# A change to a kernel

A Trainium2 kernel in Tile. Each change is traced through the code before it is run; then its result is given, and at the end why.

## The inputs

From the reference program:

~~~python
D_MODEL = 1024
BATCH = 1
SEQ = 512
DEPTH = 2
GRID_W = 64
CTX_LEN = 256
HEAD_DIM = 64
CONV_W = 512
CONV_K = 31
NA_HEADS = 8
NA_W = NA_HEADS * HEAD_DIM
NA_KH_MAX = 8
NA_KW = 16
NA_QCW = 16
NA_KCW = 32
NA_NCB = GRID_W // NA_QCW
GQA_Q_HEADS = 8
GQA_KV_HEADS = 2
GQA_Q_W = GQA_Q_HEADS * HEAD_DIM
GQA_KV_W = GQA_KV_HEADS * HEAD_DIM
Q_BLOCK = 128
N_BRANCH = 3
FFN_HIDDEN = ((8 * D_MODEL + 767) // 768) * 256
ROPE_THETA = 10000.0
EPS = 1e-6
NEG = -1e30
IN_SPLITS = (2 * CONV_W, NA_W, NA_W, NA_W, GQA_Q_W, GQA_KV_W, GQA_KV_W, N_BRANCH * D_MODEL)
IN_WIDTH = sum(IN_SPLITS)
kernel_name = "hybrid_conv_natten_gqa_diffusion_trunk"
_drawn_inputs = setup_inputs
def setup_inputs(seed: int = 0) -> dict:
    key = jax.random.key(seed)
    ks = jax.random.split(key, 23)
    L, D = DEPTH, D_MODEL
    def nrm(k, shape, s):
        return jax.random.normal(k, shape, jnp.float32) * s
    return {
        "x": nrm(ks[0], (BATCH, SEQ, D), 1.0),
        "c": nrm(ks[1], (BATCH, D), 1.0),
        "ctx": nrm(ks[2], (BATCH, CTX_LEN, D), 1.0),
        "c_ctx": nrm(ks[3], (D,), 1.0),
        "w_mod": nrm(ks[4], (L, D, 6 * D), 0.5 * D ** -0.5),
        "b_mod": nrm(ks[5], (L, 6 * D), 0.01),
        "norm1_g": 1.0 + nrm(ks[6], (L, D), 0.05),
        "norm2_g": 1.0 + nrm(ks[7], (L, D), 0.05),
        "w_in": nrm(ks[8], (L, D, IN_WIDTH), D ** -0.5),
        "conv_w": nrm(ks[9], (L, CONV_K, CONV_W), CONV_K ** -0.5),
        "conv_b": nrm(ks[10], (L, CONV_W), 0.01),
        "conv_ln_g": 1.0 + nrm(ks[11], (L, CONV_W), 0.05),
        "conv_ln_b": nrm(ks[12], (L, CONV_W), 0.01),
        "w_conv_out": nrm(ks[13], (L, CONV_W, D), CONV_W ** -0.5),
        "na_rpb": nrm(ks[14], (L, NA_HEADS, 2 * NA_KH_MAX - 1, 2 * NA_KW - 1), 0.1),
        "w_na_out": nrm(ks[15], (L, NA_W, D), NA_W ** -0.5),
        "q_norm_g": 1.0 + nrm(ks[16], (L, HEAD_DIM), 0.05),
        "k_norm_g": 1.0 + nrm(ks[17], (L, HEAD_DIM), 0.05),
        "w_gqa_out": nrm(ks[18], (L, GQA_Q_W, D), GQA_Q_W ** -0.5),
        "w_out": nrm(ks[19], (L, D, D), D ** -0.5),
        "w_ffn_in": nrm(ks[20], (L, D, 2 * FFN_HIDDEN), D ** -0.5),
        "w_ffn_out": nrm(ks[21], (L, FFN_HIDDEN, D), FFN_HIDDEN ** -0.5),
        "final_g": 1.0 + nrm(ks[22], (D,), 0.05),
    }
def setup_inputs(seed=0):
    import zlib
    import numpy as np
    out = dict(_drawn_inputs(seed))
    spreads = {}
    factors = {'b_mod': 4.298,
     'norm1_g': 6.256,
     'conv_b': 8.0,
     'conv_ln_g': 6.424,
     'conv_ln_b': 8.0,
     'na_rpb': 8.0,
     'q_norm_g': 8.0,
     'k_norm_g': 8.0}
    for name, (base, spread) in spreads.items():
        noise = np.random.default_rng([zlib.crc32(name.encode()), seed]).standard_normal(out[name].shape)
        drawn = base * np.exp(spread * noise) if base else spread * noise
        out[name] = __import__('jax').numpy.asarray(drawn.astype(out[name].dtype))
    for name, factor in factors.items():
        out[name] = (out[name] * factor).astype(out[name].dtype)
    return out
~~~

## The kernel

This version passes the check below. Parts that the changes do not touch are left out, as marked.

~~~python
from contextlib import ExitStack
import concourse.bass as bass
import concourse.tile as tile
from concourse import mybir
from concourse._compat import with_exitstack
from concourse.masks import make_identity
F32 = mybir.dt.float32
F32R = mybir.dt.float32r
AF = mybir.ActivationFunctionType
ALU = mybir.AluOpType
AX = mybir.AxisListType
PSUM = bass.MemoryType.PSUM
DRAM = bass.MemoryType.DRAM
PE = mybir.EngineType.PE
SP = mybir.EngineType.SP
P = 128
DEPTH = 2
D = 1024
KT = D // P
SEQ = 512
CTX = 256
TOK = SEQ + CTX
EPS = 1e-6
NEG = -1e30
NPRE = 3
SKEW = 3
NHID = 22
HID_CHUNKS = ((0, 8), (8, 7), (15, 7))
TAPS = 31
PAD = 15
TUNE = dict(nu=31, hid=14, ahead=0, ps=(3, 2, 2, 1), rb=2, pre=(10, 10, 15, 15), ub=6, mp=False, bgp=1.2, gp=(4, 4, 4, 4), wb=3)
V_N1, V_N2, V_CB, V_LG, V_LB, V_CW, V_BM = 0, 8, 16, 20, 24, 28, 152
V_LAYER = 200
V_FINAL = DEPTH * V_LAYER
NVEC = V_FINAL + 8
def f32(ap):
    return ap.bitcast(F32)
@with_exitstack
def trunk(es: ExitStack, tc: tile.TileContext, xin, cvec, vecs, gq, rope, wmod_s, wmod_r, w_in, w_gqa,
          rpb, w_br, w_out, w_fi, w_fo, out):
    nc = tc.nc
    act, dve, pool, pe, dma = nc.scalar, nc.vector, nc.gpsimd, nc.tensor, nc.sync
    cp = es.enter_context(tc.tile_pool(name="const", bufs=1))
    mp = es.enter_context(tc.tile_pool(name="main", bufs=1))
    dp = es.enter_context(tc.tile_pool(name="spill", bufs=1, space=DRAM))
    pp = es.enter_context(tc.tile_pool(name="psum", bufs=1, space=PSUM))
    NU = TUNE["nu"]
    def unit(name, dt=F32):
        return mp.tile([P, TOK], dt, tag="u", bufs=NU, name=name)
    def wide(name, dt=F32):
        return mp.tile([P, 816], dt, tag="U", bufs=6, name=name)
    def small(name, n):
        return mp.tile([P, n], F32, tag="sm%d" % n, bufs=8, name=name)
    PS_BUFS = dict(zip(("mm", "s", "t", "o"), TUNE["ps"]))
    def psum(tag, name):
        return pp.tile([P, 512], F32, tag=tag, bufs=PS_BUFS[tag], name=name)
    turn = [0]
    def psum_any(name):
        turn[0] += 1
        return psum(("mm", "s", "mm", "s", "s")[turn[0] % 5], name)
    ident = cp.tile([P, P], F32, name="ident")
    make_identity(nc, ident)
    ones = cp.tile([P, P], F32, name="ones")
    dve.memset(ones, 1.0)
    mhalf = cp.tile([P, 24], F32, name="mhalf")
    dve.memset(mhalf, -0.5)
    cT = cp.tile([P, KT, 2], F32, name="cT")
    dma.dma_start(cT, cvec)
    vec = cp.tile([P, NVEC], F32, name="vec")
    dma.dma_start(vec, vecs)
    cs = cp.tile([P, KT, 2], F32, name="cs")
    cth = cp.tile([P, KT, 2], F32, name="cth")
    act.activation(cth, cT, AF.Tanh, scale=0.5)
    dve.tensor_scalar(cth, cth, 0.5, 0.5, ALU.mult, ALU.add)
    dve.tensor_mul(cs, cth, cT)
    cs4 = cp.tile([P, KT, 4], F32R, name="cs4")
    dve.tensor_copy(cs4[:, :, 0:2], cs)
    dve.tensor_sub(cs4[:, :, 2:4], cs, f32(cs4[:, :, 0:2]))
    sel = cp.tile([4, 2], F32, name="sel")
    dve.tensor_add(sel, ident[0:4, 0:2], ident[0:4, 2:4])
    mods = [cp.tile([P, 48, 2], F32, name="mods%d" % l) for l in range(DEPTH)]
    scl1 = [cp.tile([P, KT, 2], F32, name="scl1_%d" % l) for l in range(DEPTH)]
    scl2 = [cp.tile([P, KT, 2], F32, name="scl2_%d" % l) for l in range(DEPTH)]
    hlb = cp.tile([P, DEPTH * 4], F32, name="hlb")
    for l in range(DEPTH):
        dve.tensor_scalar(hlb[:, l * 4:l * 4 + 4], vec[:, l * V_LAYER + V_LB:l * V_LAYER + V_LB + 4],
                          0.5, None, ALU.mult)
    xd = dp.tile([KT, P, TOK], F32, name="xd")
    gd = [dp.tile([24, P, TOK], F32, name="gd%d" % l) for l in range(DEPTH)]
    od = [dp.tile([8, P, TOK], F32, name="od%d" % l) for l in range(DEPTH)]
    def lv(l, off, n=1):
        b = l * V_LAYER + off
        return vec[:, b:b + n]
    last_lo = [None]
    start_dma = [None]
    def load_w(src, n):
        raw = mp.tile([P, 1024], F32, tag="wraw", bufs=TUNE["rb"], name="wraw")
        with tc.issue_after(start_dma[0]):
            dma.dma_start(raw[:, :n], src)
        hi = mp.tile([P, 1024], F32R, tag="whi", bufs=TUNE["wb"], name="whi")
        lo = mp.tile([P, 1024], F32R, tag="wlo", bufs=TUNE["wb"], name="wlo")
        act.copy(hi[:, :n], raw[:, :n])
        last_lo[0] = dve.tensor_sub(lo[:, :n], raw[:, :n], f32(hi[:, :n])).ins
        return hi, lo
    def load_wk(src, k):
        hi, lo = load_w(src, k * P)
        return (hi[:, :k * P].rearrange("p (k f) -> p k f", k=k),
                lo[:, :k * P].rearrange("p (k f) -> p k f", k=k))
    def group_steps(ps, wk, ah, al, c0, c1):
        n = len(ah)
        i = 0
        for k in range(n):
            for w, a in ((wk[0], ah), (wk[0], al), (wk[1], ah)):
                pe.matmul(ps[:, :c1 - c0], w[:, k, :], a[k][:, c0:c1], start=i == 0, stop=i == 3 * n - 1)
                i += 1
            yield 3 * (c1 - c0)
    def drain(steps):
        for _ in steps:
            pass
    def group(*args):
        drain(group_steps(*args))
    def mods_start(sp, blk):
        ps = psum(("mm", "s", "mm", "s")[blk], "mps")
        for kk in range(KT // 2):
            raw = sp.tile([P, 1024], F32, tag="sraw", bufs=4, name="sraw")
            start_dma[0] = dma.dma_start(raw, wmod_s[blk, kk]).ins
            hi = sp.tile([P, 1024], F32R, tag="shi", bufs=3, name="shi")
            lo = sp.tile([P, 1024], F32R, tag="slo", bufs=3, name="slo")
            act.copy(hi, raw)
            dve.tensor_sub(lo, raw, f32(hi))
            for i in range(2):
                k = kk * 2 + i
                for j, w in enumerate((hi, lo)):
                    pe.matmul(ps[0:4, :], cs4[:, k, :], w[:, i * 512:i * 512 + 512],
                              start=k + j == 0, stop=k + j == KT)
        row = sp.tile([4, 512], F32, tag="srow", bufs=2, name="srow")
        act.copy(row, ps[0:4, :])
        po = psum("t", "mpo")
        for i in range(4):
            pe.matmul(po[:, 2 * i:2 * i + 2], row[:, i * P:i * P + P], sel, start=True, stop=True)
        f0 = blk * 4
        dve.tensor_tensor(mods[0][:, f0:f0 + 4, :], po[:, 0:8].rearrange("p (i v) -> p i v", v=2),
                          lv(0, V_BM + f0, 4).unsqueeze(2).broadcast_to([P, 4, 2]), ALU.add)
    def mods_rest(rp, l, blk, nv=2, on_pool=False):
        st = {}
        def piece(k):
            raw = rp.tile([P, 512], F32, tag="mraw", bufs=2, name="mraw")
            dma.dma_start(raw, wmod_r[l, blk, k])
            if k == 0:
                st["a"] = mp.tile([P, 2, 512], F32, tag="macc", bufs=1, name="macc")
            a = st["a"]
            for v in range(nv):
                c = cs[:, k, v:v + 1]
                if on_pool:
                    if k == 0:
                        pool.tensor_scalar(a[:, v, :], raw, c, 1.0, ALU.mult, ALU.mult)
                    else:
                        t = rp.tile([P, 512], F32, tag="mtmp", bufs=1, name="mtmp")
                        pool.tensor_scalar(t, raw, c, 1.0, ALU.mult, ALU.mult)
                        pool.tensor_add(a[:, v, :], a[:, v, :], t)
                elif k == 0:
                    dve.tensor_scalar(a[:, v, :], raw, c, None, ALU.mult)
                else:
                    dve.scalar_tensor_tensor(a[:, v, :], raw, c, a[:, v, :], ALU.mult, ALU.add)
        def fin():
            ps = psum("t", "mps")
            a = st["a"]
            for i in range(4):
                for v in range(nv):
                    c = i * 2 + v
                    pe.matmul(ps[:, c:c + 1], a[:, v, i * P:(i + 1) * P], ones[:, 0:1], start=True, stop=True)
            f0 = blk * 4
            dve.tensor_tensor(mods[l][:, f0:f0 + 4, 0:nv],
                              ps[:, 0:8].rearrange("p (i v) -> p i v", v=2)[:, :, 0:nv],
                              lv(l, V_BM + f0, 4).unsqueeze(2).broadcast_to([P, 4, nv]), ALU.add)
        return [lambda k=k: piece(k) for k in range(KT)] + [None, None, fin]
    def make_scale(dst, l, goff, m0, nv=2):
        for v in range(nv):
            dve.scalar_tensor_tensor(dst[:, :, v], mods[l][:, m0:m0 + 8, v], 1.0, lv(l, goff, 8),
                                     ALU.add, ALU.mult)
    def make_scale_part(f):
        for v in range(2):
            dve.scalar_tensor_tensor(scl1[0][:, f:f + 4, v], mods[0][:, 8 + f:12 + f, v], 1.0,
                                     lv(0, V_N1 + f, 4), ALU.add, ALU.mult)
    def col_power(acc, offs, scale, name):
        n = len(offs)
        ps = psum("t", "ss")
        for j, o in enumerate(offs):
            pe.matmul(ps[:, j:j + 1], acc[:, o:o + P], ones[:, 0:1], start=True, stop=True)
        v = small(name + "v", 24)
        dve.tensor_scalar(v[:, :n], ps[:, :n], scale, EPS, ALU.mult, ALU.add)
        r = small(name + "r", 24)
        pool.tensor_tensor(r[:, :n], v[:, :n], mhalf[:, :n], ALU.pow)
        return r
    def bcast_diag(r, n):
        dg = unit("dg")
        dve.tensor_tensor(dg[:, :n * P].rearrange("p (n t) -> p n t", t=P),
                          ident.unsqueeze(1).broadcast_to([P, n, P]),
                          r[:, :n].unsqueeze(2).broadcast_to([P, n, P]), ALU.mult)
        return dg
    def bcast_mm(dg, n, tag, name):
        res = []
        for c0 in range(0, n * P, 512):
            c1 = min(c0 + 512, n * P)
            ps = psum(tag, name)
            pe.matmul(ps[:, :c1 - c0], ones, dg[:, c0:c1], start=True, stop=True)
            res.append((ps, c0, c1))
        return res
    def bcast_cols(r, n, tag, name):
        return bcast_mm(bcast_diag(r, n), n, tag, name)
    def square_acc(xt, acc, f, c0, c1):
        if f == 0:
            act.activation(acc[:, c0:c1], xt[:, c0:c1], AF.Square)
        else:
            sq = unit("sq")
            act.activation(sq[:, c0:c1], xt[:, c0:c1], AF.Square)
            dve.tensor_add(acc[:, c0:c1], acc[:, c0:c1], sq[:, c0:c1])
    def norm_mod(xts, acc, segs, l, scl, m0, H=None, r=None):
        lo_c, hi_c = segs[0][0], segs[-1][1]
        n = (hi_c - lo_c) // P
        if r is None:
            r = col_power(acc, [lo_c + j * P for j in range(n)], 1.0 / D, "n")
        bc = bcast_cols(r, n, "s", "nbc")
        if H is None:
            H = [], []
        for k in range(KT):
            t = unit("nt")
            if len(H[0]) <= k:
                H[0].append(unit("hh", F32R))
                H[1].append(unit("hl", F32R))
            h, lo = H[0][k], H[1][k]
            for c0, c1, v in segs:
                ps, b0 = [(q, lo_c + q0) for q, q0, q1 in bc if lo_c + q0 <= c0 < lo_c + q1][0]
                dve.scalar_tensor_tensor(t[:, c0:c1], xts[k][:, c0:c1], scl[:, k, v:v + 1],
                                         ps[:, c0 - b0:c1 - b0], ALU.mult, ALU.mult)
                sh = mods[l][:, m0 + k, v:v + 1]
                act.activation(h[:, c0:c1], t[:, c0:c1], AF.Identity, bias=sh)
                dve.scalar_tensor_tensor(lo[:, c0:c1], t[:, c0:c1], sh, f32(h[:, c0:c1]), ALU.add, ALU.subtract)
        return H
    def ranges(T):
        return [(c0, min(c0 + 512, T)) for c0 in range(0, T, 512)]
    def skewed(segs, T, skew=True):
        if not skew:
            return [(f, q, None) for f in range(KT) for q in segs]
        whole = segs if segs[0][2] != segs[1][2] else [(0, T, 0)]
        res = [(f, q, None) for f in range(KT - SKEW) for q in whole]
        return res + [(f, q, q if f == KT - 1 else None) for q in segs for f in range(KT - SKEW, KT)]
    BOTH = [(0, SEQ, 0), (SEQ, TOK, 1)]
    xts = []
    acc = unit("acc")
    with tc.tile_pool(name="start", bufs=1) as sp, tc.manual_schedule(engines={PE, SP}):
        for f in range(KT):
            xt = unit("x0")
            dma.dma_start(xt, xin[f])
            square_acc(xt, acc, f, 0, TOK)
            xts.append(xt)
        mods_start(sp, 0)
        start_r = col_power(acc, [j * P for j in range(TOK // P)], 1.0 / D, "n")
        mods_start(sp, 2)
        make_scale_part(0)
        mods_start(sp, 1)
        mods_start(sp, 3)
        make_scale_part(4)
    H = None
    for l in range(DEPTH):
        last = l == DEPTH - 1
        TQ = SEQ if last else TOK
        NTQ = TQ // P
        segs = [(0, 256, 0), (256, SEQ, 0)] if last else BOTH
        bg = []
        def bg_step(n):
            with tc.issue_after(last_lo[0]):
                while n > 0 and bg:
                    b = bg.pop(0)
                    if b is None:
                        return
                    b()
                    n -= 1
        def bg_all():
            while bg:
                bg_step(len(bg))
        if l == 0:
            H = norm_mod(xts, acc, BOTH, l, scl1[l], 0, r=start_r)
        hh, hl = H
        mrg = {}
        def load_branch(sl):
            yield 0
            h, lo, o = unit("aoh", F32R), unit("aol", F32R), unit("aor")
            dma.dma_start(o[:, :TQ], od[l][sl - 4, :, :TQ])
            act.copy(h[:, :TQ], o[:, :TQ])
            dve.tensor_sub(lo[:, :TQ], o[:, :TQ], f32(h[:, :TQ]))
            mrg["o", sl] = (h, lo)
        def branch(f, b):
            fp, fi = f // 2, f % 2
            if fi == 0 or ("w", fp, b) not in mrg:
                mrg["w", fp, b] = load_wk(w_br[l, b, fp], 8)
            w = mrg["w", fp, b]
            if b == 0:
                mrg["y", f] = unit("ys")
            y = mrg["y", f]
            tg = unit("tg")
            dma.dma_start(tg[:, :TQ], gd[l][b * 8 + f, :, :TQ])
            wk = (w[0][:, fi * 4:fi * 4 + 4, :], w[1][:, fi * 4:fi * 4 + 4, :])
            src = [mrg["o", b * 4 + k] for k in range(4)]
            for c0, c1 in ranges(TQ):
                ps = psum_any("br")
                yield from group_steps(ps, wk, [q[0] for q in src], [q[1] for q in src], c0, c1)
                if b == 0:
                    dve.scalar_tensor_tensor(y[:, c0:c1], tg[:, c0:c1], 1.0, ps[:, :c1 - c0], ALU.add, ALU.mult)
                else:
                    dve.scalar_tensor_tensor(tg[:, c0:c1], tg[:, c0:c1], 1.0, ps[:, :c1 - c0], ALU.add, ALU.mult)
                    pool.tensor_add(y[:, c0:c1], y[:, c0:c1], tg[:, c0:c1])
        with tc.tile_pool(name="att%d" % l, bufs=1) as ap:
            gt = ap.tile([P, 4, 64], F32, tag="gt", bufs=1, name="gt")
            dma.dma_start(gt, gq[l])
            rraw = unit("rraw")
            dma.dma_start(rraw, rope)
            rr = rraw.rearrange("p (t z d) -> p t z d", t=6, z=2)
            tabs = []
            for i, sc in ((0, 0.125), (2, 1.0)):
                tb = unit("rtab")
                tv = tb.rearrange("p (t z d) -> p t z d", t=6, z=2)
                for z in range(2):
                    g = gt[:, i + z, :].unsqueeze(1).broadcast_to([P, 6, 64])
                    dve.scalar_tensor_tensor(tv[:, :, z, :], rr[:, :, z, :], sc, g, ALU.mult, ALU.mult)
                tabs.append(tv)
            def rope_norm(raw, tok0, ntok, nh, tab):
                n = ntok * nh
                sq = unit("rsq")
                act.activation(sq[:, :n * 64], raw[:, :n * 64], AF.Square)
                ss = small("rss", 24)
                dve.tensor_reduce(ss[:, :n], sq[:, :n * 64].rearrange("p (n d) -> p n d", d=64), AX.X, ALU.add)
                dve.tensor_scalar(ss[:, :n], ss[:, :n], 1.0 / 64, EPS, ALU.mult, ALU.add)
                r = small("rr", 24)
                pool.tensor_tensor(r[:, :n], ss[:, :n], mhalf[:, :n], ALU.pow)
                rv = raw.rearrange("p (n d) -> p n d", d=64)
                dve.tensor_tensor(rv, rv, r[:, :n].unsqueeze(2).broadcast_to([P, n, 64]), ALU.mult)
                r4 = raw.rearrange("p (t h d) -> p t h d", t=ntok, h=nh)
                tb = unit("rtb")
                t4 = tb[:, :n * 64].rearrange("p (t h d) -> p t h d", t=ntok, h=nh)
# ... lines 341 to 355 left out
                if nlat:
                    w = nlat * nh * 64
                    dve.tensor_add(raw[:, :w], raw[:, :w], tb[:, :w])
            FIRST = ("mm", "s", "s", "mm", "s")
            def load_gqa(ch):
                return [load_w(w_gqa[l, ch, i], 1024) for i in range(2)]
            def gqa_steps(ps, w2, t):
                i = 0
                for k in range(KT):
                    wh, wl = w2[k // 4]
                    o = (k % 4) * 256
                    for a, w in ((hh, wh), (hh, wl), (hl, wh)):
                        pe.matmul(ps[:, :256], a[k][:, t * P:(t + 1) * P], w[:, o:o + 256],
                                  start=i == 0, stop=i == 3 * KT - 1)
                        i += 1
                    yield 3 * 256
            def split2(ps, hi, lo, c0, c1, scale=None):
                n = c1 - c0
                if scale is None:
                    act.copy(hi[:, c0:c1], ps[:, :n])
                    dve.tensor_sub(lo[:, c0:c1], ps[:, :n], f32(hi[:, c0:c1]))
                else:
                    act.activation(hi[:, c0:c1], ps[:, :n], AF.Copy, scale=scale)
                    dve.scalar_tensor_tensor(lo[:, c0:c1], ps[:, :n], scale, f32(hi[:, c0:c1]),
                                             ALU.mult, ALU.subtract)
            def stack_q(hi, lo, T):
                res = []
                for h in range(2):
                    q = unit("qs", F32R)
                    dma.dma_start(f32(q)[0:64, :T], f32(hi)[h * 64:h * 64 + 64, :T])
                    dma.dma_start(f32(q)[64:128, :T], f32(lo)[h * 64:h * 64 + 64, :T])
                    res.append(q)
                return res
            def stack_k(hi, lo):
                res = []
                for h in range(2):
                    pr = []
                    for src in (hi, lo):
                        k = unit("ks", F32R)
                        dma.dma_start(f32(k)[0:64], f32(src)[h * 64:h * 64 + 64])
                        dma.dma_start(f32(k)[64:128], f32(src)[h * 64:h * 64 + 64])
                        pr.append(k)
                    res.append(pr)
                return res
            def transpose_pair(src, T, tag):
                hi = unit("th", F32R)
                lo = unit("tl", F32R)
                for c0, c1 in ranges(T):
                    ps = psum(tag, "tp")
                    for t in range(c0 // P, c1 // P):
                        pe.transpose(ps[:, t * P - c0:t * P - c0 + P], src(t), ident)
                    split2(ps, hi, lo, c0, c1)
                return hi, lo
            w2 = load_gqa(2)
            kraw = unit("kraw")
            gv = [unit("gv", F32R).rearrange("p (t h z d) -> p t h z d", t=3, h=2, z=2) for _ in range(2)]
            for t in range(6):
                ps = psum(FIRST[t % 5], "gq")
                drain(gqa_steps(ps, w2, t))
                act.copy(kraw[:, t * P:(t + 1) * P], ps[:, 0:P])
                vps = ps[:, P:2 * P].rearrange("p (h d) -> p h d", h=2)
                act.copy(gv[t // 3][:, t % 3, :, 0, :], vps)
                dve.tensor_tensor(gv[t // 3][:, t % 3, :, 1, :], vps, f32(gv[t // 3][:, t % 3, :, 0, :]),
                                  ALU.subtract)
            rope_norm(kraw, 0, 6, 2, tabs[1])
            gk = []
            def turn_k():
                gk.extend(stack_k(*transpose_pair(lambda t: kraw[:, t * P:(t + 1) * P], TOK, "s")))
            gq_st = {}
            plan = []
            def next_w():
                while len(plan) > 0 and len(ready) < 2:
                    ready.append(plan.pop(0)())
                return ready.pop(0)
            ready = []
            def gqa_q_chunk(ch):
                steps = []
                def tok(t):
                    if t == 0:
                        gq_st["w"] = load_gqa(ch) if ch == 0 else next_w()
                        gq_st["raw"] = [unit("qraw") for _ in range(2)]
                    ps = psum(FIRST[t % 5] if ch == 0 else "mm", "gq")
                    yield from gqa_steps(ps, gq_st["w"], t)
                    act.copy(gq_st["raw"][t // 3][:, (t % 3) * 256:(t % 3) * 256 + 256], ps[:, :256])
                def fin():
                    raw = gq_st["raw"]
                    if NTQ == 4:
                        rope_norm(raw[0], 0, 3, 4, tabs[0])
                        rope_norm_q1(raw[1])
                    else:
                        for i in range(2):
                            rope_norm(raw[i], 3 * i, 3, 4, tabs[0])
                def turn_pair(pr):
                    yield 0
                    raw = gq_st["raw"]
                    hi, lo = transpose_pair(
                        lambda t: raw[t // 3][:, (t % 3) * 256 + pr * P:(t % 3) * 256 + pr * P + P], TQ,
                        "s" if ch == 0 else "mm")
                    gq_st[ch * 2 + pr] = stack_q(hi, lo, TQ)
                def rope_norm_q1(raw1):
                    rope_norm(raw1[:, 0:256], 3, 1, 4, tabs[0])
                def tok_fin(t):
                    yield from tok(t)
                    if t == NTQ - 1:
                        fin()
# ... lines 461 to 465 left out
            UW = TQ + 2 * PAD + (0 if last else PAD)
            YW = UW - 2 * PAD
            utiles, ytiles = [], []
            def utile(name):
                return wide(name)[:, :UW]
            def conv_taps(j, t):
                if t == 0:
                    ytiles.append(utile("y"))
                u, y = utiles[j], ytiles[j]
                w = lv(l, V_CW + j * TAPS + t)
                if t == 0:
                    dve.tensor_scalar(y[:, :YW], u[:, 0:YW], w, lv(l, V_CB + j), ALU.mult, ALU.add)
                else:
                    dve.scalar_tensor_tensor(y[:, :YW], u[:, t:t + YW], w, y[:, :YW], ALU.mult, ALU.add)
            def glu(j):
# ... lines 481 to 487 left out
                for c0, c1 in ranges(TQ):
                    ps = psum("mm", "ga")
                    group(ps, wk, hh, hl, c0, c1)
                    act.activation(sg[:, c0:c1], ps[:, :c1 - c0], AF.Tanh, scale=0.5)
                    dve.tensor_scalar(sg[:, c0:c1], sg[:, c0:c1], 0.5, 0.5, ALU.mult, ALU.add)
                wk = load_wk(w_in[l, j], KT)
                for c0, c1 in ranges(TQ):
                    ps = psum("mm", "va")
                    group(ps, wk, hh, hl, c0, c1)
                    if c0 == 0:
# ... lines 498 to 506 left out
            def ln_bcast(dg, name):
                bc = bcast_mm(dg, len(offs), "mm", "lbc")
                t = utile(name)
                act.copy(t[:, 0:SEQ], bc[0][0][:, 0:SEQ])
                if not last:
                    pool.memset(t[:, SEQ:SEQ + PAD], 0.0)
                    act.copy(t[:, SEQ + PAD:YW], bc[1][0][:, 0:CTX])
                return t
            def ln_mean():
                s = utile("lns")
                dve.tensor_add(s[:, :YW], ytiles[0][:, :YW], ytiles[1][:, :YW])
                dve.tensor_add(s[:, :YW], s[:, :YW], ytiles[2][:, :YW])
                dve.tensor_add(s[:, :YW], s[:, :YW], ytiles[3][:, :YW])
                ln["s"] = s
            def ln_mean2():
                s = ln["s"]
                ps = psum("t", "lnm")
                for j, o in enumerate(offs):
                    pe.matmul(ps[:, j:j + 1], s[:, o:o + P], ones[:, 0:1], start=True, stop=True)
                m = small("lnmean", 24)
                dve.tensor_scalar(m[:, :len(offs)], ps[:, :len(offs)], 1.0 / 512, None, ALU.mult)
                ln["m"] = bcast_diag(m, len(offs))
            def ln_mean3():
                ln["mean"] = ln_bcast(ln["m"], "lnmb")
            def ln_center(j):
                y = ytiles[j]
                dve.tensor_sub(y[:, :YW], y[:, :YW], ln["mean"][:, :YW])
                if j == 0:
                    ln["ss"] = utile("lnss")
                    act.activation(ln["ss"][:, :YW], y[:, :YW], AF.Square)
                else:
                    sq = unit_sq()
                    act.activation(sq[:, :YW], y[:, :YW], AF.Square)
                    dve.tensor_add(ln["ss"][:, :YW], ln["ss"][:, :YW], sq[:, :YW])
            def unit_sq():
                if "sq" not in ln:
                    ln["sq"] = ln["mean2"] = utile("lnsq")
                return ln["sq"]
            def ln_rstd():
                ln["r"] = bcast_diag(col_power(ln["ss"], offs, 1.0 / 512, "ln"), len(offs))
            def ln_rstd2():
                ln["rb"] = ln_bcast(ln["r"], "lnrb")
            def ln_out(j):
# ... lines 550 to 553 left out
                th = utile("lnth")
                act.activation(th[:, :YW], y[:, :YW], AF.Tanh, bias=hlb[:, l * 4 + j:l * 4 + j + 1], scale=0.5)
                dve.tensor_scalar(y[:, :YW], y[:, :YW], b, 0.5, ALU.add, ALU.mult)
                dve.scalar_tensor_tensor(y[:, :YW], th[:, :YW], 1.0, y[:, :YW], ALU.add, ALU.mult)
# ... lines 558 to 560 left out
                def v4(t):
                    return t[:, 0:SEQ].rearrange("p (h r c) -> p h r c", h=8, r=8)
                act.copy(v4(h), src)
                dve.tensor_tensor(v4(lo), src, v4(f32(h)), ALU.subtract)
                if not last:
                    act.copy(h[:, SEQ:TOK], y[:, SEQ + PAD:YW])
                    dve.tensor_sub(lo[:, SEQ:TOK], y[:, SEQ + PAD:YW], f32(h[:, SEQ:TOK]))
                mrg["o", j] = (h, lo)
# ... lines 569 to 573 left out
            if l == 0:
                more = []
                for blk in range(4, 10):
                    more += mods_rest(ap, 0, blk, on_pool=TUNE["mp"])
                more.append(lambda: make_scale(scl2[0], 0, V_N2, 32))
                nb, nm_ = len(bg), len(more)
# ... lines 580 to 582 left out
            def na_pair(p):
                st = {}
                def q_part(r):
                    if r[0] == 0:
                        st["w"] = next_w()
                        st["hi"], st["lo"] = unit("nqh", F32R), unit("nql", F32R)
                    ps = psum("mm", "nq")
                    yield from group_steps(ps, st["w"], hh, hl, *r)
                    split2(ps, st["hi"], st["lo"], *r, scale=0.125)
                    if r[1] == TQ:
                        na_st["q", p] = stack_q(st["hi"], st["lo"], TQ)
                def k_part(r):
                    if r[0] == 0:
                        st["w"] = next_w()
                        st["hi"], st["lo"] = unit("nkh", F32R), unit("nkl", F32R)
                    ps = psum("mm", "nk")
                    yield from group_steps(ps, st["w"], hh, hl, *r)
                    split2(ps, st["hi"], st["lo"], *r)
                    if r[1] == TOK:
                        na_st["k", p] = stack_k(st["hi"], st["lo"])
                def v_part(r):
                    if r[0] == 0:
                        st["w"] = next_w()
                        st["v"] = unit("nvf")
                    ps = psum("mm", "nv")
                    yield from group_steps(ps, st["w"], hh, hl, *r)
                    act.copy(st["v"][:, r[0]:r[1]], ps[:, :r[1] - r[0]])
                def v_turn(starts):
                    yield 0
                    vs = na_st.setdefault(("v", p), {})
                    if True:
                        vt = unit("nv", F32R).rearrange("p (t h z d) -> p t h z d", t=3, h=2, z=2)
                        tp = psum("t", "nvt")
                        for i, s0 in enumerate(starts):
                            pe.transpose(tp[:, i * P:(i + 1) * P], st["v"][:, s0:s0 + P], ident)
                        tv = tp[:, :3 * P].rearrange("p (t h d) -> p t h d", t=3, h=2)
                        act.copy(vt[:, :, :, 0, :], tv)
                        dve.tensor_tensor(vt[:, :, :, 1, :], tv, f32(vt[:, :, :, 0, :]), ALU.subtract)
                        for i, s0 in enumerate(starts):
                            vs[s0] = vt[:, i]
                vt = [lambda s=s: v_turn(s) for s in ((0, 128, 256), (384, 512, 640), (64, 192, 320))]
                def steps(part, w, T):
                    return [(r, (lambda: load_wk(w_in[l, w], KT)) if r[0] == 0 else None, part) for r in ranges(T)]
                return (steps(k_part, 12 + p, TOK) + steps(q_part, 8 + p, TQ), steps(v_part, 16 + p, TOK), vt)
            def gate(g):
                st = {}
                def part(r):
                    if r[0] == 0:
                        st["w"] = next_w()
                    ps = psum("mm", "gt")
                    yield from group_steps(ps, st["w"], hh, hl, *r)
                    t = ap.tile([P, 512], F32, tag="gtan", bufs=2, name="gtan")
                    act.activation(t[:, :r[1] - r[0]], ps[:, :r[1] - r[0]], AF.Tanh, scale=0.5)
                    dma.dma_start(gd[l][g, :, r[0]:r[1]], t[:, :r[1] - r[0]])
                def first():
                    return load_wk(w_in[l, 20 + g], KT)
                return [(r, first if r[0] == 0 else None, part) for r in ranges(TQ)]
            st_o = {}
            def unit_s(u, qi):
                K = u["k"]
                for qt in (u["qt"][qi],):
                    qc = slice(qt * P, qt * P + P)
                    pt = ap.tile([P, TOK], F32, tag="p", bufs=4, name="pt")
                    sm = small("sm", 4)
                    nm = small("nm", 4)
                    Q = u["q"]
                    def score(o, k0, k1):
                        pe.matmul(o, Q[:, qc], K[0][:, k0:k1], start=True, stop=False)
                        pe.matmul(o, Q[:, qc], K[1][:, k0:k1], start=False, stop=True)
                    if u["kind"] == "na":
                        k0 = 64 * (0, 1, 3, 4)[qt]
                        s = psum("s", "s")
                        score(s[:, 256:512], SEQ, TOK)
                        score(s[:, 0:256], k0, k0 + 256)
                        m = small("m", 4)
                        dve.tensor_reduce(m[:, 0:1], s[:, 256:512], AX.X, ALU.max)
                        b = u["bias"][:, (0, 1, 1, 2)[qt], :]
                        dve.tensor_tensor_reduce(out=s[:, 0:256], in0=s[:, 0:256], in1=b, scale=1.0,
                                                 scalar=m[:, 0:1], op0=ALU.add, op1=ALU.max,
                                                 accum_out=m[:, 1:2])
# ... lines 663 to 665 left out
                    elif u["kind"] == "gqa":
                        s1 = psum("s", "s")
                        score(s1, 0, SEQ)
                        s2 = psum("s", "s")
                        score(s2[:, :CTX], SEQ, TOK)
                        dve.tensor_reduce(nm[:, 1:2], s1, AX.X, ALU.max, negate=True)
                        dve.tensor_reduce(nm[:, 2:3], s2[:, :CTX], AX.X, ALU.max, negate=True)
                        dve.tensor_tensor(nm[:, 0:1], nm[:, 1:2], nm[:, 2:3], ALU.min)
                        act.activation(pt[:, 0:SEQ], s1, AF.Exp, bias=nm[:, 0:1], accum_out=sm[:, 1:2])
# ... lines 675 to 677 left out
                    else:
                        s = psum("s", "s")
                        score(s[:, :CTX], SEQ, TOK)
                        dve.tensor_reduce(nm[:, 0:1], s[:, :CTX], AX.X, ALU.max, negate=True)
                        act.activation(pt[:, 0:CTX], s[:, :CTX], AF.Exp, bias=nm[:, 0:1], accum_out=sm[:, 0:1])
                        w = CTX
# ... lines 684 to 687 left out
            def unit_t(u, qi):
                nk = u["w"] // P
                if qi == 0:
                    u["pT"] = [ap.tile([P, 1536], F32R, tag="pT", bufs=3, name=n)[:, :2 * nk * P].rearrange(
                        "p (q k t) -> p q k t", q=2, k=nk) for n in ("pTh", "pTl")]
                hv, lw = u["pT"]
                step = 3 if nk == 6 else nk
                if True:
                    for k0 in range(0, nk, step):
                        ps = psum("t", "pt")
                        for k in range(k0, k0 + step):
                            pe.transpose(ps[:, (k - k0) * P:(k - k0 + 1) * P], u["p"][qi][:, k * P:(k + 1) * P], ident)
                        pv = ps[:, :step * P].rearrange("p (k t) -> p k t", k=step)
                        act.copy(hv[:, qi, k0:k0 + step, :], pv)
                        dve.tensor_tensor(lw[:, qi, k0:k0 + step, :], pv, f32(hv[:, qi, k0:k0 + step, :]),
                                          ALU.subtract)
            def unit_v(u):
                hv, lw = u["pT"]
                h = u["h"]
                if u["first"]:
                    st_o["ps"] = psum("o", "o")
                ops = st_o["ps"]
                c = 256 * u["jp"]
                if u["kind"] == "na":
                    seq = [(u["v"][SEQ + (k - 2) * P][:, h], m[:, :, k, :], c, 256) for k in (2, 3) for m in (hv, lw)]
                    for qi, qt in enumerate(u["qt"]):
                        k0 = 64 * (0, 1, 3, 4)[qt]
                        seq += [(u["v"][k0 + k * P][:, h], m[:, qi, k, :], c + qi * P, P)
                                for k in (0, 1) for m in (hv, lw)]
                else:
                    nk = u["w"] // P
                    vs = u["v"]
                    seq = [(vs(k), m[:, :, k, :], c, 256) for k in range(nk) for m in (hv, lw)]
                for i, (v, m, o, n) in enumerate(seq):
                    pe.matmul(ops[:, o:o + n], v.rearrange("p z d -> p (z d)"), m, start=i == 0, stop=i == len(seq) - 1)
                if not u["end"]:
                    return
                n, c0 = u["span"], u["c0"]
                if u["new"]:
                    st_o["o"] = ap.tile([P, TOK], F32, tag="oe", bufs=2, name="oe")
# ... lines 728 to 730 left out
                tmp = ap.tile([P, 512], F32, tag="oh", bufs=1, name="oh")
                act.copy(tmp[a:a + 64, :n], ops[b:b + 64, :n])
                dve.tensor_add(o[a:a + 64, c0:c0 + n], ops[a:a + 64, :n], tmp[a:a + 64, :n])
                if u["done"]:
                    if u["slot"] == 7:
                        h, lo = unit("aoh", F32R), unit("aol", F32R)
                        act.copy(h[:, :TQ], o[:, :TQ])
                        dve.tensor_sub(lo[:, :TQ], o[:, :TQ], f32(h[:, :TQ]))
                        mrg["o", 7] = (h, lo)
                    else:
                        dma.dma_start(od[l][u["slot"] - 4, :, :TQ], o[:, :TQ])
            def head_units(kind, p, sub, get):
                res = []
                for jp in range(2):
                    res.append(dict(kind=kind, jp=jp, qt=(2 * jp, 2 * jp + 1), first=jp == 0, end=jp == 1,
                                    span=SEQ, c0=0, new=sub == 0, sub=sub, done=last and sub == 1, get=get,
                                    slot=(4 if kind == "na" else 8) + p))
                if not last:
                    res.append(dict(kind="ctx", jp=0, qt=(4, 5), first=True, end=True, span=CTX, c0=SEQ, new=False,
                                    sub=sub, done=sub == 1, get=get, slot=(4 if kind == "na" else 8) + p))
                return res
            def gqa_get(p, sub):
                def get(u):
                    kv = p // 2
                    u["q"] = gq_st[p][sub]
                    u["k"] = gk[kv]
                    k0 = 4 if u["kind"] == "ctx" else 0
                    u["v"] = lambda k: gv[(k + k0) // 3][:, (k + k0) % 3, kv]
                    u["h"] = kv
                return get
            bias_st = {}
            def na_get(p, sub):
                def get(u):
# ... lines 764 to 772 left out
                    if u["jp"] == 0:
                        bias_st["b"] = ap.tile([P, 3, 256], F32, tag="bias", bufs=2, name="bias")
# ... lines 775 to 780 left out
            def add(steps, label=None):
                for q in steps:
                    if isinstance(q, tuple):
                        r, w, part = q
                        if w is not None:
                            plan.append(w)
                        q = lambda r=r, part=part: part(r)
                    fills.append(q)
                if label is not None:
                    need[label] = len(fills)
# ... lines 791 to 846 left out
            def fill_to(n):
                while done[0] < n:
                    advance()
            def pull(cols):
                while spent[0] < cols:
                    if advance() is None:
                        return
            AHEAD = TUNE["ahead"]
            def start(i, qi):
                if i >= nu:
                    return
                u = units[i]
                if qi == 0:
                    fill_to(need[units[min(i + AHEAD, nu - 1)]["need"]])
                    u["get"](u)
                unit_s(u, qi)
# ... lines 863 to 898 left out
        with tc.tile_pool(name="mrg%d" % l, bufs=1) as gp:
# ... lines 900 to 902 left out
            for f in range(KT):
# ... lines 904 to 906 left out
                h = gp.tile([P, TOK], F32R, tag="yhl", bufs=16, name="yh")
                lo = gp.tile([P, TOK], F32R, tag="yhl", bufs=16, name="yl")
# ... lines 909 to 914 left out
            H = None
            wks = {}
            for f, (c0, c1, v), end in skewed(segs, TQ):
                if f not in wks:
                    wks[f] = load_wk(w_out[l, f], KT)
                xo = gp.tile([P, SEQ], F32, tag="xo", bufs=2, name="xo")
# ... lines 921 to 926 left out
                if end:
                    H = norm_mod(xts, acc, [end], l, scl2[l], 24, H)
        hh, hl = H
        with tc.tile_pool(name="ffn%d" % l, bufs=1) as fp_:
# ... lines 931 to 943 left out
            for ci, (k0, nk) in enumerate(HID_CHUNKS):
                lastc = ci == len(HID_CHUNKS) - 1
                gh, gl = [], []
                for i in range(k0, k0 + nk):
                    rs = [(c0, c1) for c0, c1, v in segs] if i < 3 else ranges(TQ)
                    sg = fp_.tile([P, TOK], F32, tag="sg", bufs=2, name="sg")
# ... lines 950 to 955 left out
                    h = fp_.tile([P, TOK], F32R, tag="hid", bufs=TUNE["hid"], name="hidh")
                    lo = (wide("hidl", F32R) if i % 2 else
                          fp_.tile([P, TOK], F32R, tag="hid", bufs=TUNE["hid"], name="hidl"))
# ... lines 959 to 968 left out
                if lastc:
                    acc = unit("acc")
                    bg_all()
                    H = None
                wks = {}
                for f, (c0, c1, v), end in skewed(segs if lastc else [(c0, c1, v) for v, (c0, c1) in
# ... lines 975 to 986 left out
                    if not last:
                        if v == 0:
                            dma.dma_start(xd[f, :, c0:c1], xts[f][:, c0:c1])
                        if end:
                            H = norm_mod(xts, acc, [end], 1, scl1[1], 0, H)
# ... lines 992 to 1002 left out
def layout(i):
    import numpy as np
    L = DEPTH
    a = {k: np.asarray(v) for k, v in i.items()}
    perm = np.arange(SEQ).reshape(8, 8, 8).transpose(1, 0, 2).reshape(-1)
    def c(t):
        return np.ascontiguousarray(t)
    def fm(t):
        return t.T.reshape(KT, P, -1)
# ... lines 1012 to 1014 left out
    def cols(t, n):
        return t.reshape(n, P).T
# ... lines 1017 to 1042 left out
    def ftiles(w):
        n = w.shape[2] // P
        return w.reshape(L, KT, P, n, P).transpose(0, 3, 2, 1, 4).reshape(L, n, P, KT * P)
# ... lines 1046 to 1070 left out
def kernel(**inputs):
# ... lines 1072 to 1076 left out
    args = {k: nc.dram_tensor(k, v.shape, mybir.dt.from_np(v.dtype), kind="ExternalInput").ap()
            for k, v in arrays.items()}
    args["out"] = nc.dram_tensor("out", (KT, P, SEQ), F32, kind="ExternalOutput").ap()
# ... lines 1080 to 1087 left out
~~~

## The check

Each version is built for the chip and then run in the instruction-level simulator with its race detector on. The run must end, and the outputs must be finite and agree with the reference within bounds. A version can fail by a data race, a semaphore race, a deadlock, NaN or inf, wrong values, a read of memory that it has not written, or a refusal by the build. The simulator fills memory that was never written with NaN and refuses most reads of bytes that still belong to an earlier tile. Tile gives a tile its slot at its first write; tiles of one tag take their slots in the order in which the code first writes them, while other ready work may be reordered; a deadlock over slots is found when the kernel is built.

## Change 1, to the kernel above

~~~diff
--- before.py
+++ after.py
@@ -73,11 +73,6 @@
     act.activation(cth, cT, AF.Tanh, scale=0.5)
     dve.tensor_scalar(cth, cth, 0.5, 0.5, ALU.mult, ALU.add)
     dve.tensor_mul(cs, cth, cT)
-    cs4 = cp.tile([P, KT, 4], F32R, name="cs4")
-    dve.tensor_copy(cs4[:, :, 0:2], cs)
-    dve.tensor_sub(cs4[:, :, 2:4], cs, f32(cs4[:, :, 0:2]))
-    sel = cp.tile([4, 2], F32, name="sel")
-    dve.tensor_add(sel, ident[0:4, 0:2], ident[0:4, 2:4])
     mods = [cp.tile([P, 48, 2], F32, name="mods%d" % l) for l in range(DEPTH)]
     scl1 = [cp.tile([P, KT, 2], F32, name="scl1_%d" % l) for l in range(DEPTH)]
     scl2 = [cp.tile([P, KT, 2], F32, name="scl2_%d" % l) for l in range(DEPTH)]
@@ -122,22 +117,16 @@
     def mods_start(sp, blk):
         ps = psum(("mm", "s", "mm", "s")[blk], "mps")
         for kk in range(KT // 2):
-            raw = sp.tile([P, 1024], F32, tag="sraw", bufs=4, name="sraw")
+            raw = sp.tile([P, 1024], F32, tag="sraw", bufs=8, name="sraw")
             start_dma[0] = dma.dma_start(raw, wmod_s[blk, kk]).ins
-            hi = sp.tile([P, 1024], F32R, tag="shi", bufs=3, name="shi")
-            lo = sp.tile([P, 1024], F32R, tag="slo", bufs=3, name="slo")
-            act.copy(hi, raw)
-            dve.tensor_sub(lo, raw, f32(hi))
             for i in range(2):
                 k = kk * 2 + i
-                for j, w in enumerate((hi, lo)):
-                    pe.matmul(ps[0:4, :], cs4[:, k, :], w[:, i * 512:i * 512 + 512],
-                              start=k + j == 0, stop=k + j == KT)
-        row = sp.tile([4, 512], F32, tag="srow", bufs=2, name="srow")
-        act.copy(row, ps[0:4, :])
+                pe.matmul(ps[0:2, :], cs[:, k, :], raw[:, i * 512:i * 512 + 512], start=k == 0, stop=k == KT - 1)
+        row = sp.tile([2, 512], F32, tag="srow", bufs=2, name="srow")
+        act.copy(row, ps[0:2, :])
         po = psum("t", "mpo")
         for i in range(4):
-            pe.matmul(po[:, 2 * i:2 * i + 2], row[:, i * P:i * P + P], sel, start=True, stop=True)
+            pe.transpose(po[:, 2 * i:2 * i + 2], row[:, i * P:i * P + P], ident[0:2, 0:2])
         f0 = blk * 4
         dve.tensor_tensor(mods[0][:, f0:f0 + 4, :], po[:, 0:8].rearrange("p (i v) -> p i v", v=2),
                           lv(0, V_BM + f0, 4).unsqueeze(2).broadcast_to([P, 4, 2]), ALU.add)
@@ -187,6 +176,8 @@
         ps = psum("t", "ss")
         for j, o in enumerate(offs):
             pe.matmul(ps[:, j:j + 1], acc[:, o:o + P], ones[:, 0:1], start=True, stop=True)
+        return power(ps, n, scale, name)
+    def power(ps, n, scale, name):
         v = small(name + "v", 24)
         dve.tensor_scalar(v[:, :n], ps[:, :n], scale, EPS, ALU.mult, ALU.add)
         r = small(name + "r", 24)
@@ -215,12 +206,12 @@
             sq = unit("sq")
             act.activation(sq[:, c0:c1], xt[:, c0:c1], AF.Square)
             dve.tensor_add(acc[:, c0:c1], acc[:, c0:c1], sq[:, c0:c1])
-    def norm_mod(xts, acc, segs, l, scl, m0, H=None, r=None):
+    def norm_mod(xts, acc, segs, l, scl, m0, H=None, bc=None):
         lo_c, hi_c = segs[0][0], segs[-1][1]
         n = (hi_c - lo_c) // P
-        if r is None:
+        if bc is None:
             r = col_power(acc, [lo_c + j * P for j in range(n)], 1.0 / D, "n")
-        bc = bcast_cols(r, n, "s", "nbc")
+            bc = bcast_cols(r, n, "s", "nbc")
         if H is None:
             H = [], []
         for k in range(KT):
@@ -247,17 +238,23 @@
         return res + [(f, q, q if f == KT - 1 else None) for q in segs for f in range(KT - SKEW, KT)]
     BOTH = [(0, SEQ, 0), (SEQ, TOK, 1)]
     xts = []
-    acc = unit("acc")
     with tc.tile_pool(name="start", bufs=1) as sp, tc.manual_schedule(engines={PE, SP}):
+        n0 = TOK // P
+        ps = psum("o", "ss")
         for f in range(KT):
             xt = unit("x0")
             dma.dma_start(xt, xin[f])
-            square_acc(xt, acc, f, 0, TOK)
+            sq = unit("sq")
+            act.activation(sq, xt, AF.Square)
+            for j in range(n0):
+                pe.matmul(ps[:, j:j + 1], sq[:, j * P:j * P + P], ones[:, 0:1],
+                          start=f + j == 0, stop=f == KT - 1 and j == n0 - 1)
             xts.append(xt)
+        r = power(ps, n0, 1.0 / D, "n")
         mods_start(sp, 0)
-        start_r = col_power(acc, [j * P for j in range(TOK // P)], 1.0 / D, "n")
         mods_start(sp, 2)
         make_scale_part(0)
+        bc0 = bcast_cols(r, n0, "s", "nbc")
         mods_start(sp, 1)
         mods_start(sp, 3)
         make_scale_part(4)
@@ -280,7 +277,7 @@
             while bg:
                 bg_step(len(bg))
         if l == 0:
-            H = norm_mod(xts, acc, BOTH, l, scl1[l], 0, r=start_r)
+            H = norm_mod(xts, None, BOTH, l, scl1[l], 0, bc=bc0)
         hh, hl = H
         mrg = {}
         def load_branch(sl):
~~~

### Trace

1. The diff, hunk by hunk.
- Constants: `cs4` [P,8,4] F32R and `sel` [4,2] are removed from pool `const`.
- `mods_start`: `sraw` goes from 4 to 8 buffers and tags `shi`/`slo` go. The matmuls take `cs[:, k, :]` and `raw` into `ps[0:2, :]`. `row` becomes [2,512], and four `pe.transpose` calls write `po`.
- `col_power`: its tail becomes `power(ps, n, scale, name)`.
- `norm_mod`: parameter `r` becomes `bc`.
- Start block: `acc` goes. Squares are summed on PE into one PSUM tile of tag "o". `bcast_cols(r, n0, "s", "nbc")` is issued between `mods_start(sp, 2)` and `mods_start(sp, 1)`.
- Layer 0: `norm_mod(xts, None, BOTH, ..., bc=bc0)`.

2. Removed constants. Apart from its own construction, which goes too, `cs4` was read only in the old matmuls and `sel` only in the old `po` matmuls, and both uses go in the same diff. `cs` is written by `dve.tensor_mul(cs, cth, cT)` before any use. Closed among the printed lines.

3. Projection matmul. The stationary operand `cs[:, k, :]` is [128,2] F32 and the moving operand is [128,512] F32, so the output is [2,512] in one bank of 512 fp32. For kk=0, i=0, k=0: `start` is true. For kk=1, i=1, k=3: neither flag. For kk=3, i=1, k=7: `stop` is true. That makes eight products over D=1024, one chain per bank. Both operands are F32, and the output is fp32 in PSUM. Closed by `start=k == 0, stop=k == KT - 1`.

4. Transpose. `row` is [2,512], fully written by `act.copy(row, ps[0:2, :])`. Each input slice is [2,128], the identity is `ident[0:2, 0:2]`, and the output is `po[:, 2*i:2*i+2]`, [128,2]. For i=0 columns 0..1 are written, for i=3 columns 6..7. The DVE reads `po[:, 0:8]`, all written. Does one transpose clearing the bank's bits harm the earlier columns? The Trainium skill's page "PSUM — Partial Sum Buffer" says that only bits are cleared, not data, and nothing accumulates here. Closed.

5. Start pool space. Before: `sraw` 4×4 KiB, `shi` 3×4 and `slo` 3×4, 40 KiB. After: 8×4 = 32 KiB. `srow` stays 2×2 KiB. The pool shrinks by 8 KiB, so no space question remains.

6. Sum of squares on PE. `ps = psum("o", "ss")` takes the only "o" slot. f=0, j=0 has `start=True` and output [128,1], so all four quadrants' bits of the bank are cleared and column 0 is overwritten. f=0, j=1..5 have no start. Do they add onto old data? The same PSUM page says that a matmul without `first_mm` overwrites where the bit is clear, so columns 1..5 are overwritten. At f=4 all six columns accumulate, and f=7, j=5 carries `stop`. `power` reads `ps[:, :6]`, all written. Another writer of the bank between them would need the "o" slot, and the tile holds it. The values equal the former column sums. Closed.

7. Tag "u". Live during the start are 8 `x0` tiles and at most 8 `sq` tiles, 16, plus `dg` later, 17, against `nu=31`. The PE consumes each `sq` in order f=0..7, with no dependence on later work. Closed.

8. Name `acc`. `acc = unit("acc")` at the top is gone. Layer 0's first `norm_mod` gets `None` and never reaches `col_power`, since `bc` is given. The merge phase passes `acc`, whose assignment could lie in the left-out lines between the `yhl` tiles and `if end:`. The printed lines do not decide this, so the verdict does not rest on it.

9. PSUM tag "s" around `bc0`. `TUNE["ps"]` is (3, 2, 2, 1) zipped with ("mm", "s", "t", "o"), so "s" has 2 slots. The first writes, in code order:
- `mods_start(sp, 0)`: tag "mm", then "t" for `po`.
- `mods_start(sp, 2)`: index 2 of the tuple, "mm", then "t".
- `bcast_cols(r, 6, "s", "nbc")`: n*P = 768, so c0=0 gives a tile for 0..512 and c0=512 a tile for 512..768. Both are "s", and both slots are taken.
- `mods_start(sp, 1)`: index 1, "s". This third "s" tile needs one of the two `nbc` tiles released.
- `mods_start(sp, 3)`: index 3, "s", a fourth.

10. When are the `nbc` tiles released? Their readers are the `scalar_tensor_tensor` calls in `norm_mod`, for k=0..7: BOTH's (0,512,0) reads the first tile and (512,768,1) the second. The last reader of each is k=7. That instruction also reads `scl[:, k, v:v + 1]`, that is `scl1[0][:, 7, v]`.

11. Who writes `scl1[0][:, 7, v]`? `make_scale_part(4)` writes `scl1[0][:, 4:8, v]` from `mods[0][:, 12:16, v]`. `mods[0][:, 12:16]` is f0=12, blk=3, written at the end of `mods_start(sp, 3)`. For k=0..3 `make_scale_part(0)` suffices, from blk 2 at columns 8..11, which is done. From k=4 on the DVE cannot proceed until blk 3 is projected.

12. Can the scheduler get round it? The question is whether `mods_start(sp, 3)` could get a slot without an `nbc` release. Its `ps` is "s" too, and it comes behind `mods_start(sp, 1)` both in the tag's order and on PE, whose order is fixed by `tc.manual_schedule(engines={PE, SP})`. The first matmul of blk 1 waits for an `nbc` slot, blk 3 stands behind it, and the `nbc` slots wait for k=7, which waits for blk 3. The cycle is: `nbc` release → `norm_mod` k=4..7 → `make_scale_part(4)` → blk 3 → "s" slot → `nbc` release. The third "mm" slot is no help, since each tile's tag is fixed.

13. Had it been so before? Formerly only the [P,24] SBUF tile `start_r` was made early, and `bcast_cols` ran inside `norm_mod`, after blk 1 and blk 3 had taken and left their "s" tiles through `act.copy(row, ...)`. The change moved two PSUM tiles ahead of them, so the cycle is new and does not depend on timing.

14. Remaining place: `bcast_diag` takes `dg` from tag "u" and both its matmuls read written columns 0..768. The values in `bc0` would be right; only their holding time matters.

15. Weighing. The arithmetic of the new fp32 projection, the transposes and the shared-bank square sums closes. The slot cycle of steps 9 to 12 is certain on every schedule and is met when slots are assigned at build, before any simulated value exists. The `acc` name in unseen lines remains only a small alternative. The forecast is a deadlock over PSUM tag "s".

Verdict before the run: it deadlocks (chance of passing: 3 in 100).

### Result

The version deadlocked.

~~~text
DeadlockException: Deadlock detected!
Tile mps_246 (needed by I-249, InstMatmult from kernel.py::124) is waiting for a slot of tag 's' of pool 'psum' (bufs=2); all of that tag's slots are held by nbc_242, nbc_244.
Tile gq_606 (needed by I-607, InstMatmult from kernel.py::365) is waiting for a slot of tag 'mm' of pool 'psum' (bufs=3); all of that tag's slots are held by gq_400, gq_484, gq_540.
Tile whi_600 (needed by I-602, InstTensorCopy from kernel.py::97) is waiting for a slot of tag 'whi' (without tag= or offset=, a tile's tag is its name) of pool 'main' (bufs=3); all of that tag's slots are held by whi_387, whi_393, whi_594.
Tile wraw_863 (needed by I-864, InstDMACopy from kernel.py::94) is waiting for a slot of tag 'wraw' (without tag= or offset=, a tile's tag is its name) of pool 'main' (bufs=2); all of that tag's slots are held by wraw_598, wraw_803.
If the tiles on a line above must be live at the same time, raise bufs= for their tag or give some of them another tag.
  line 1077, in kernel: with tile.TileContext(nc) as tc:
~~~

## Trying a fix

Steps 9 to 12 found this fault: mps_246 is block 1's projection tile, and nbc_242 and nbc_244 are bc0's halves filling both "s" slots. The early broadcast needs slots that blocks 1 and 3 do not use; "mm" has three, and blocks 0 and 2 have finished with theirs.

~~~diff
--- before.py
+++ after.py
@@ -255,5 +255,5 @@
         mods_start(sp, 2)
         make_scale_part(0)
-        bc0 = bcast_cols(r, n0, "s", "nbc")
+        bc0 = bcast_cols(r, n0, "mm", "nbc")
         mods_start(sp, 1)
         mods_start(sp, 3)
~~~

Blocks 1 and 3 now find the two "s" slots free, so block 3 feeds make_scale_part(4) and norm_mod can release both broadcast tiles. Those hold two of three "mm" slots; the later "gq" tiles on "mm" wait for norm_mod, whose output their matmuls need anyway, so no new cycle forms. No PSUM is added. Left are the shared-bank square sums and acc in left-out lines, both judged small risks. Chance of passing: 88 in 100.

The patched version passed the check.

The run confirms that moving the early broadcast to tag "mm" ends the deadlock; it does not show how the slots turn over, and the patched version was not run on a chip. The patch cures the fault and keeps the broadcast early. It gives up two of the three "mm" slots until `norm_mod` has read them. By the printed code, issuing `bc0` after `mods_start(sp, 3)` would also break the cycle, but that version was not run. "bc0's halves" is inexact: the tiles cover 512 and 256 columns.

## Why change 1 failed

Tile gives a tile its slot at its first write, and a slot is free again only after the last use of the tile in it. PE also keeps the written order of the start block's instructions under `tc.manual_schedule(engines={PE, SP})`. So a tile whose last reader depends on later PE work must not hold a slot which that work needs. Before the change the broadcast ran inside `norm_mod`, behind all four blocks.

On a chip. The build stops while the instructions are being ordered, so no program exists and nothing reaches a chip.

The trace in hindsight. The forecast was right, by the right cause. Steps 9 to 12 decided it, and they hold: the holders, the claimant, the fixed order on PE and the dependence on block 3. Step 8 left the removed `acc` to left-out lines. The patched version changes only the broadcast's tag, so its pass settles that the name is no fault, and likewise bears out steps 3, 4 and 6 for the simulator.

To carry over. When a broadcast into PSUM is moved earlier, list the tag's slots it holds until its last reader, and check that the tag has slots enough left for whatever this reader depends on. Tiles of one tag are first written in the order of the code, so this holds also where no engine's order is fixed.
